# Reordered late sum-of-squares reduction for the final norm, spread over its three partial inputs and issued earlier on the tensor queue

A Trainium2 kernel in raw Bass, reviewed for correctness before it was run.

## The reference

~~~python
import jax, jax.numpy as jnp
from jax import lax
import numpy as np
D_MODEL = 1024
BATCH = 1
SEQ = 1024
DEPTH = 1
MEM_LEN = 256
D_MIX = D_MODEL
SB_HEAD_DIM = 64
SB_WIDTH = D_MIX // 2
SB_HEADS = SB_WIDTH // SB_HEAD_DIM
POOL_WIDTH = D_MIX - SB_WIDTH
POOL_WINDOWS = (2, 4, 8, 16)
POOL_GROUPS = len(POOL_WINDOWS)
POOL_GROUP_DIM = POOL_WIDTH // POOL_GROUPS
IN_COLS = 3 * SB_WIDTH + POOL_WIDTH
Q_BLOCK = 128
MEM_HEADS = 4
MEM_HEAD_DIM = D_MODEL // MEM_HEADS
D_FF = 256 * ((8 * D_MODEL // 3 + 255) // 256)
FFN_RESIDUAL_WEIGHT = 0.5
EPS = 1e-6
kernel_name = "hybrid_stickbreaking_pool_macaron_layer"
def rmsnorm(x, g):
    xf = x.astype(jnp.float32)
    xf = xf * lax.rsqrt(jnp.mean(xf * xf, axis=-1, keepdims=True) + EPS)
    return xf.astype(x.dtype) * g
def swiglu(h, w_gate, w_up, w_down):
    return (jax.nn.silu(h @ w_gate) * (h @ w_up)) @ w_down
def stick_breaking_attention(q, k, v):
    S = q.shape[2]
    scale = q.shape[-1] ** -0.5
    outs = []
    for i in range(S // Q_BLOCK):
        q0 = i * Q_BLOCK
        kv_len = q0 + Q_BLOCK
        q_blk = q[:, :, q0:kv_len]
        k_pre = k[:, :, :kv_len]
        v_pre = v[:, :, :kv_len]
        z = jnp.einsum("bhqd,bhkd->bhqk", q_blk, k_pre).astype(jnp.float32) * scale
        q_pos = q0 + jnp.arange(Q_BLOCK)
        k_pos = jnp.arange(kv_len)
        strict = k_pos[None, :] < q_pos[:, None]
        log_rest = jnp.where(strict, jax.nn.log_sigmoid(-z), 0.0)
        suffix = lax.cumsum(log_rest, axis=3, reverse=True) - log_rest
        a = jnp.where(strict, jnp.exp(jax.nn.log_sigmoid(z) + suffix), 0.0)
        outs.append(jnp.einsum("bhqk,bhkd->bhqd", a.astype(v.dtype), v_pre))
    return jnp.concatenate(outs, axis=2)
def causal_multiscale_pool(u):
    B, S, _ = u.shape
    uf = u.astype(jnp.float32).reshape(B, S, POOL_GROUPS, POOL_GROUP_DIM)
    cs = jnp.concatenate([jnp.zeros_like(uf[:, :1]), jnp.cumsum(uf, axis=1)], axis=1)
    pos = jnp.arange(S)
    pooled = []
    for g, w in enumerate(POOL_WINDOWS):
        hi = cs[:, 1:, g]
        lo = cs[:, jnp.maximum(pos + 1 - w, 0), g]
        count = jnp.minimum(pos + 1, w).astype(jnp.float32)
        pooled.append((hi - lo) / count[None, :, None])
    pooled = jnp.stack(pooled, axis=2)
    return (pooled - uf).astype(u.dtype)
def memory_cross_attention(h, mem_n, w_q, w_kv, w_o):
    B, S, _ = h.shape
    M = mem_n.shape[1]
    q = (h @ w_q).reshape(B, S, MEM_HEADS, MEM_HEAD_DIM)
    kv = (mem_n @ w_kv).reshape(B, M, 2, MEM_HEADS, MEM_HEAD_DIM)
    k, v = kv[:, :, 0], kv[:, :, 1]
    s = jnp.einsum("bshd,bmhd->bhsm", q, k).astype(jnp.float32) * (MEM_HEAD_DIM ** -0.5)
    p = jax.nn.softmax(s, axis=-1).astype(v.dtype)
    o = jnp.einsum("bhsm,bmhd->bshd", p, v).reshape(B, S, D_MODEL)
    return o @ w_o
def parallel_head_group_mixer(h, w_in, w_pool, pool_scale, w_out):
    B, S, _ = h.shape
    proj = h @ w_in
    q, k, v, u = jnp.split(proj, [SB_WIDTH, 2 * SB_WIDTH, 3 * SB_WIDTH], axis=-1)
    to_heads = lambda t: t.reshape(B, S, SB_HEADS, SB_HEAD_DIM).transpose(0, 2, 1, 3)
    o_sb = stick_breaking_attention(to_heads(q), to_heads(k), to_heads(v))
    o_sb = o_sb.transpose(0, 2, 1, 3).reshape(B, S, SB_WIDTH)
    pooled = causal_multiscale_pool(u)
    o_pool = jnp.einsum("bsgc,gcd->bsgd", pooled, w_pool).reshape(B, S, POOL_WIDTH) * pool_scale
    return jnp.concatenate([o_sb, o_pool], axis=-1) @ w_out
def setup_inputs(seed: int = 0) -> dict:
    key = jax.random.key(seed)
    ks = jax.random.split(key, 24)
    def dense(k, shape, fan_in):
        return jax.random.normal(k, shape, jnp.float32) * fan_in ** -0.5
    def gain(k, shape):
        return 1.0 + 0.02 * jax.random.normal(k, shape, jnp.float32)
    L, D = DEPTH, D_MODEL
    return {
        "x": jax.random.normal(ks[0], (BATCH, SEQ, D), jnp.float32),
        "mem": jax.random.normal(ks[1], (BATCH, MEM_LEN, D), jnp.float32),
        "ffn1_norm": gain(ks[2], (L, D)),
        "ffn1_w_gate": dense(ks[3], (L, D, D_FF), D),
        "ffn1_w_up": dense(ks[4], (L, D, D_FF), D),
        "ffn1_w_down": dense(ks[5], (L, D_FF, D), D_FF),
        "mix_norm": gain(ks[6], (L, D)),
        "w_in": dense(ks[7], (L, D, IN_COLS), D),
        "w_pool": dense(ks[8], (L, POOL_GROUPS, POOL_GROUP_DIM, POOL_GROUP_DIM), POOL_GROUP_DIM),
        "pool_scale": gain(ks[9], (L, POOL_WIDTH)),
        "w_out": dense(ks[10], (L, D_MIX, D), D_MIX),
        "mem_q_norm": gain(ks[11], (L, D)),
        "mem_kv_norm": gain(ks[12], (L, D)),
        "mem_w_q": dense(ks[13], (L, D, D), D),
        "mem_w_kv": dense(ks[14], (L, D, 2 * D), D),
        "mem_w_o": dense(ks[15], (L, D, D), D),
        "ffn2_norm": gain(ks[16], (L, D)),
        "ffn2_w_gate": dense(ks[17], (L, D, D_FF), D),
        "ffn2_w_up": dense(ks[18], (L, D, D_FF), D),
        "ffn2_w_down": dense(ks[19], (L, D_FF, D), D_FF),
        "final_norm": gain(ks[20], (D,)),
    }
def reference(x, mem, ffn1_norm, ffn1_w_gate, ffn1_w_up, ffn1_w_down, mix_norm, w_in, w_pool,
              pool_scale, w_out, mem_q_norm, mem_kv_norm, mem_w_q, mem_w_kv, mem_w_o,
              ffn2_norm, ffn2_w_gate, ffn2_w_up, ffn2_w_down, final_norm):
    for l in range(DEPTH):
        x = x + FFN_RESIDUAL_WEIGHT * swiglu(rmsnorm(x, ffn1_norm[l]), ffn1_w_gate[l], ffn1_w_up[l], ffn1_w_down[l])
        x = x + parallel_head_group_mixer(rmsnorm(x, mix_norm[l]), w_in[l], w_pool[l], pool_scale[l], w_out[l])
        x = x + memory_cross_attention(rmsnorm(x, mem_q_norm[l]), rmsnorm(mem, mem_kv_norm[l]),
                                       mem_w_q[l], mem_w_kv[l], mem_w_o[l])
        x = x + FFN_RESIDUAL_WEIGHT * swiglu(rmsnorm(x, ffn2_norm[l]), ffn2_w_gate[l], ffn2_w_up[l], ffn2_w_down[l])
    return rmsnorm(x, final_norm)
_drawn_inputs = setup_inputs
def setup_inputs(seed=0):
    import zlib
    import numpy as np
    out = dict(_drawn_inputs(seed))
    spreads = {}
    factors = {'ffn1_norm': 6.43,
     'mix_norm': 4.202,
     'pool_scale': 5.936,
     'mem_q_norm': 8.0,
     'mem_kv_norm': 8.0,
     'ffn2_norm': 22.798,
     'final_norm': 8.691}
    for name, (base, spread) in spreads.items():
        noise = np.random.default_rng([zlib.crc32(name.encode()), seed]).standard_normal(out[name].shape)
        drawn = base * np.exp(spread * noise) if base else spread * noise
        out[name] = __import__('jax').numpy.asarray(drawn.astype(out[name].dtype))
    for name, factor in factors.items():
        out[name] = (out[name] * factor).astype(out[name].dtype)
    return out
~~~

## The kernel before

This version passed the check below.

Parts that the change does not touch are left out, as marked.

~~~python
from contextlib import ExitStack
import concourse.bass as bass
from concourse import mybir
ALU = mybir.AluOpType
ACT = mybir.ActivationFunctionType
F32 = mybir.dt.float32
F32R = mybir.dt.float32r
AX_X = mybir.AxisListType.X
P = 128
HALF = 512
EPS = 1e-6
POOL_WINDOWS = (2, 4, 8, 16)
PAD = max(POOL_WINDOWS)
def layer_program(nc, x, mem, ffn1_norm, ffn1_w_gate, ffn1_w_up, ffn1_w_down, mix_norm, w_in, w_pool,
                  pool_scale, w_out, mem_q_norm, mem_kv_norm, mem_w_q, mem_w_kv, mem_w_o,
                  ffn2_norm, ffn2_w_gate, ffn2_w_up, ffn2_w_down, final_norm, out):
    _, SEQ, D = x.shape
    MEM = mem.shape[1]
    F = ffn1_w_gate.shape[2]
    DC = D // P
    TC = SEQ // P
    HT = HALF // P
    FC = F // P
    PAIRS = FC // 2
    MC = MEM // P
    SBW = D // 2
    HEADS = SBW // 64
    SB_SCALE = 64 ** -0.5
    MHEADS = 4
    HD = D // MHEADS // P
    MEM_SCALE = (D // MHEADS) ** -0.5
    NG = len(POOL_WINDOWS)
    PAIR_ORDER = (0, 3, 1, 2)
    AT_BLOCKS = 24
    AT_FIRST = {0: 16, 3: 0, 1: 16, 2: 0}
    assert D == 1024 and SEQ == 2 * HALF and PAIRS == 11 and MC == 2
    ctx = ExitStack()
    with ctx:
        def sb(name, shape, dt=F32, into=ctx):
            return into.enter_context(nc.sbuf_tensor(name, shape, dt))
        def sem(name):
            return ctx.enter_context(nc.semaphore(name))
        ARENA = 220
# ... lines 44 to 60 left out
        QC = DC // 2
# ... lines 62 to 64 left out
        ORDER = (1, 6, 7, 2, 5, 4, 3)
# ... lines 66 to 158 left out
        PLACES = len(pool_hi)
# ... lines 160 to 162 left out
        BETAS = 5
# ... lines 164 to 176 left out
        q_spill_hi = nc.dram_tensor("q_spill_hi", [SBW, SEQ], F32).ap()
        q_spill_lo = nc.dram_tensor("q_spill_lo", [SBW, SEQ], F32).ap()
        k_spill_hi = nc.dram_tensor("k_spill_hi", [SBW, SEQ], F32).ap()
        k_spill_lo = nc.dram_tensor("k_spill_lo", [SBW, SEQ], F32).ap()
        h_spill = nc.dram_tensor("h_spill", [2, F, HALF], F32).ap()
        ps = ctx.enter_context(nc.psum_tensor("ps", [P, 8, HALF], F32))
# ... lines 183 to 200 left out
        BLOCKS = ("A11", "B11", "A21", "A22", "B12", "B22", "A12", "B21")
# ... lines 202 to 204 left out
        GATE_W, UP_W, DOWN_W = ((ffn1_w_gate[0], ffn2_w_gate[0]), (ffn1_w_up[0], ffn2_w_up[0]),
                                (ffn1_w_down[0], ffn2_w_down[0]))
        NM = 2 * PAIRS
        MATS = NM - 2
        def nth_product(r, m, p):
            return 7 * (MATS * r + m - 2) + ORDER.index(p) + 1
        SUMS = (5, 6, 7, 3)
# ... lines 212 to 221 left out
        QUARTERS = ("c11", "c21", "c12", "c22")
        HOME = {"c11": "c11", "c21": "s6", "c12": "s1", "c22": "s7"}
# ... lines 224 to 232 left out
        NTH = {0: 0, 2: 1, 3: 2, 4: 3, 5: 4, 6: 5}
        TMADE, TSPLIT = ("T1", "T3", "T2", "T4"), ("T2", "T1", "T3", "T4")
        C_SLOT = {(0, 0, 0): 1, (0, 0, 1): 6, (0, 1, 0): 7, (0, 1, 1): 2,
                  (1, 0, 0): 5, (1, 0, 1): 4, (1, 1, 0): 3, (1, 1, 1): 8}
        C_BANK = {(0, 0, 0): 0, (0, 0, 1): 2, (1, 0, 0): 1, (1, 0, 1): 3,
                  (0, 1, 0): 4, (0, 1, 1): 5, (1, 1, 0): 6, (1, 1, 1): 2}
        FIRST_ORDER = (((0, 0), (1, 0), (0, 1), (1, 1)), ((0, 0), (0, 1), (1, 0), (1, 1)))
# ... lines 240 to 243 left out
        STEPS = 7 * PAIRS
        PRODUCTS = (1, 5, 6, 3, 7, 2, 4)
        USES = {1: ("A11", "B11", "A21"), 5: ("A21", "A22", "B12", "B11"), 6: ("A22", "A11", "B22", "B11"),
                3: ("A12", "A21", "B22"), 7: ("A11", "B22", "B12"), 2: ("A12", "B21"), 4: ("A22", "B21")}
        INTO = {1: (0, 1), 5: (1, 0), 6: (0, 0), 3: (0, 0), 7: (1, 0), 2: (0, 1), 4: (1, 1)}
        OPENS = (1, 5, 2)
        KH = (5, 6)
# ... lines 251 to 271 left out
        MADE = len(made_at)
# ... lines 273 to 304 left out
        TILE_ORDER = {12: (1, 0, 2, 3)}
# ... lines 306 to 309 left out
        ADDS_ALL = adds_before[14]
# ... lines 311 to 352 left out
        s_out = [sem("s_out0"), sem("s_out1")]
        s_late_sq, s_late_sum, s_late_two, s_late_tot = (
            sem("s_late_sq"), sem("s_late_sum"), sem("s_late_two"), sem("s_late_tot"))
        XN3_FIRST = DC - 1
        Y_BANK = (0, 2, 4, 6, 4, 6, 0, 2)
        LATE_SQ = (4, 5, 6, 7, 0, 1, 2, 3)
        LATE_BY_POOL, LATE_BANK = HT + 1, 3
        BC_BANK = (6, 7, 6, 3, 2, 3, 2, 7)
        TOT_BANK = {2: 0, 3: 1, 4: 0, 5: 1, 6: 0, 7: 1}
        X_BY_ACT, X_BY_DVE, X_BANKS = (6, 2, 7, 4, 5), (0, 1, 3), (1, 3, 4, 5)
        SQ_ORDER = {3: (5, 4, 6, 7, 0, 1, 2, 3)}
# ... lines 364 to 378 left out
        POOL_FIRST, POOL_AMONG = 4, ((0, 1), (1, 2), (2, 3), (3, 4))
        wi = w_in[0]
        A_TILES = [("q", 0), ("k", 0), ("u", 0), ("q", 1), ("u", 1), ("k", 1), ("u", 2), ("q", 2), ("u", 3),
# ... lines 382 to 411 left out
        A_PROJ = len(a_units)
# ... lines 413 to 439 left out
        B_STEPS = tiles("out0", 0, 1) + [("mem_rms",)] + tiles("out0", 1, 3) + [("memT",)] + tiles("out0", 3, DC)
# ... lines 441 to 458 left out
        B_TILES = [step for step in B_STEPS if step[0] == "tile"]
        b_tile = {step: n for n, step in enumerate(B_TILES)}
        ADDS = ("out0", "out1", "o0", "o1")
# ... lines 462 to 473 left out
        M = HEADS * TC
        W = M // 4
# ... lines 476 to 490 left out
        STILL_BANK = a_bank[A_PROJ + 4]
        TURN_BANKS = [b for b in (4, 5, 6) if b != STILL_BANK]
# ... lines 493 to 502 left out
        def turned(nth):
            m, first = turn_of[nth]
            if by_dve(m, first):
                return s_aT_dve, copied(m, True)
            return s_aT, sum(not by_dve(k, f) for k, f in turn_of[:nth + 1])
        def aT_part(buf, m, lo_, hi_):
# ... lines 509 to 511 left out
        STICK_LAG, TURN_LAG, VALUE_LAG, OUT_LAG = 1, 4, 9, 11
# ... lines 513 to 516 left out
        EARLY = {5: 0, 4: 1, 3: 2}
# ... lines 518 to 684 left out
        def _(pool):
# ... lines 686 to 792 left out
            total = sq_all[:, LATE_SQ[0], :]
            for n in range(1, LATE_BY_POOL):
                pool.wait_ge(s_late_sq, n + 1)
                if n > 1:
                    pool.wait_ge(s_late_sum, n - 1)
                pool.tensor_tensor(total, total, sq_all[:, LATE_SQ[n], :], ALU.add).then_inc(s_late_sum, 1)
        @block.tensor
        def _(pe):
            def three(to, w_hi, w_lo, m_hi, m_lo, first, last, joins=False):
                pe.matmul(to, w_lo, m_hi, start=first, stop=False, skip_group_check=joins)
                pe.matmul(to, w_hi, m_lo, start=False, stop=False, skip_group_check=joins)
                return pe.matmul(to, w_hi, m_hi, start=False, stop=last, skip_group_check=joins)
            def norm_tot(q):
                pe.wait_ge(s_ssq, DC * (q - 1))
# ... lines 807 to 811 left out
                for j in range(HT):
                    mm = pe.matmul(ps[:, TOT_BANK[q], 2 * j:2 * j + 2],
                                   sums_sq[q // 4][:, half * HALF + j * P:half * HALF + (j + 1) * P],
                                   ones[:, 0:2], start=True, stop=True)
                mm.then_inc(s_tot, 1)
            def norm_bc(q):
                pe.wait_ge(s_diag, q + 1)
                if q == 2:
                    pe.wait_ge(p2_add, added(0, 12, 1))
                pe.matmul(ps[:, BC_BANK[q], :], ones[:], diag[:], start=True, stop=True).then_inc(s_bc, 1)
            def pair(ways, ready, norm, together, between={}):
                def chunk(w, d):
# ... lines 824 to 895 left out
                right = RIGHT1[p]
                for c in range(QC):
                    if m == 2 and right[0] == "T":
                        pe.wait_ge(t_tlo, nth_t(r, right, c))
                    mm = three(ps[:, bank1(m, p), :], w_hi[p][:, c, :], w_lo[p][:, c, :],
                               t_hi[right][:, c, :], t_lo[right][:, c, :],
                               c == 0 and p in (1, 6, 7), c == QC - 1,
                               p not in (1, 6, 7))
                mm.then_inc(p1_done, 1)
            def first_pair(r):
                def chunk(which, half, i, d, start, stop):
                    j, c = divmod(d, QC)
                    slot = C_SLOT[which, i, j]
                    if half:
                        r_hi, r_lo = (t_hi["B22"], t_lo["B22"]) if j else (b12_hi, b12_lo)
                    else:
                        r_hi, r_lo = t_hi[("B11", "B21")[j]], t_lo[("B11", "B21")[j]]
                    return three(ps[:, C_BANK[which, half, i], :], w_hi[slot][:, c, :], w_lo[slot][:, c, :],
                                 r_hi[:, c, :], r_lo[:, c, :], start, stop)
                pe.wait_ge(c_wlo, 8 * r + 2)
                if r == 0:
                    pe.wait_ge(s_xt_a, X_BY_ACT.index(C_BANK[0, 0, 1]) + 1)
                for d in range(DC):
                    if d == QC:
                        pe.wait_ge(c_wlo, 8 * r + 4)
                    pe.wait_ge(s_xn, DC * NTH[6 * r] + d + 1)
                    for i in range(2):
                        mm = chunk(0, 0, i, d, d == 0, d == DC - 1)
                        if d == DC - 1:
                            mm.then_inc(c_done, 1)
                    if r == 0 and d == 5:
                        x_turns(0, 4)
                    elif r == 1 and d == 2:
                        norm_tot(7)
                    elif r == 1 and d == 5:
                        norm_bc(7)
                if r == 0:
                    pe.wait_ge(s_xt_a, X_BY_ACT.index(BC_BANK[1]) + 1)
                    norm_bc(1)
                    x_turns(4, DC)
                    pe.wait_ge(s_xt_a, len(X_BY_ACT) + DC)
                else:
                    pe.wait_ge(s_var, 8)
                for i in range(2):
                    pe.wait_ge(c_wlo, 8 * r + 6 + 2 * i)
                    for d in range(DC):
                        mm = chunk(1, 0, i, d, d == 0, d == DC - 1)
                    mm.then_inc(c_done, 1)
                for which in range(2):
                    for i in range(2):
                        if which and i:
                            pe.wait_ge(p1_silu, nth_quarter(r, 0, "c21"))
                        for c in range(QC):
                            pe.wait_ge(t_blo, 8 * r + c + 1)
                            mm = chunk(which, 1, i, c, c == 0, False)
                        mm.then_inc(c_prod, 1)
                for which in range(2):
                    for i in range(2):
                        for c in range(QC):
                            pe.wait_ge(t_blo, 8 * r + QC + c + 1)
                            mm = chunk(which, 1, i, QC + c, False, c == QC - 1)
                        mm.then_inc(c_done, 1)
            def step_down(r, e):
                g, p, kh, _, k = steps2[e]
                pe.wait_ge(p2_lo, 2 * (STEPS * r + e) + 2)
                for j in range(HT):
                    if k == 0 and on_group[g] is not None:
                        pe.wait_ge(p2_add, added(r, on_group[g], j))
                    elif e == 0:
                        if j < 3:
                            pe.wait_ge(p1_comb, nth_comb(r, NM - 2, "c12"))
                        else:
                            pe.wait_ge(p1_h, nth_quarter(r, PAIRS - 1, "c11"))
                    elif g == 1 and k == 0:
                        pe.wait_ge(p1_comb, nth_comb(r, NM - 1, "c12"))
                    if r == 0 and g == 13 and k == 0 and j == 0:
                        pe.wait_ge(s_var, 3)
                    if r == 1 and g == 13 and k == 0:
                        pe.wait_ge(s_y, 2)
                    blk = slice(j * P, (j + 1) * P)
                    three(ps[:, bank2(g, j), :], sr_hi[:, e % 4, blk], sr_lo[:, e % 4, blk],
                          tr_hi[:, e % 4, :], tr_lo[:, e % 4, :], k == 0 and p in OPENS, k == KH[kh] - 1,
                          p not in OPENS).then_inc(p2_step, 1)
            def ffn(r):
                first_pair(r)
                for m in range(2, NM):
                    for p in ORDER:
                        product(r, m, p)
                for e in range(STEPS):
                    step_down(r, e)
                    if r == 0 and e == 68:
                        norm_tot(2)
                    if r == 0 and e == 72:
                        norm_bc(2)
                    if r == 1 and e == 66:
                        y_turn(0)
                        y_turn(1)
                    if r == 1 and e == 72:
                        y_turn(2)
                        y_turn(3)
            def y_turn(t, parts=(0, 1)):
                if t < HT:
                    pe.wait_ge(p2_add, ADDS_ALL + adds_before[12 if t < 2 else 13])
                for part in parts:
                    for c in range(4 * part, 4 * part + 4):
                        mm = pe.transpose(ps[:, Y_BANK[t] + part, (c % 4) * P:(c % 4 + 1) * P],
                                          xT[:, c, t * P:(t + 1) * P], ident[:])
                if len(parts) == 2 or (parts == (0,)) == (t != TC - 1):
                    mm.then_inc(s_yT, 1)
            def late_sums():
                for j in range(HT):
                    for n in (0, LATE_BY_POOL, DC - 1):
                        mm = pe.matmul(ps[:, LATE_BANK, 2 * j:2 * j + 2],
                                       sq_all[:, LATE_SQ[n], j * P:(j + 1) * P], ones[:, 0:2],
                                       start=n == 0, stop=n == DC - 1)
                return mm
            pe.wait_ge(s_gains, 1)
            ffn(0)
            def a_emptied(k):
                if a_after[k]:
                    pe.wait_ge(a_free, a_after[k])
            for step in a_work:
                if step[0] == "pair":
                    _, half, k = step
                    if half == 0:
                        pe.wait_ge(p2_add, max(added(0, 12, 3), added(0, 12, 0)))
                    pair([(ps[:, a_bank[k + n], :], lambda d, n=n: wa_hi[:, n, d, :],
                           lambda d, n=n: wa_lo[:, n, d, :], a_out, half) for n in range(2)],
                         [(a_lo, 1), (a_lo, 2)], 2 + half, DC if half == 0 else DC // 2,
                         {4: [lambda: norm_tot(3)], 6: [lambda: norm_bc(3)]} if half == 0 else {})
                elif step[0] == "unit":
                    _, n, half, k = step
                    pe.wait_ge(a_lo, n + 1)
                    a_emptied(k)
                    for d in range(DC):
                        mm = three(ps[:, a_bank[k], :], wa_hi[:, n % 2, d, :], wa_lo[:, n % 2, d, :],
                                   a_hi_t[half][:, d, :], a_lo_t[half][:, d, :], d == 0, d == DC - 1)
                    mm.then_inc(a_out, 1)
                else:
                    _, n, k = step
                    j = A_TILES[n][1]
                    pe.wait_ge(a_lo, n + 1)
                    for t in range(TC):
                        if j == 0:
                            a_emptied(k + t)
                        for e in range(2):
                            d = 2 * j + e
                            tt = slice(t % HT * P, (t % HT + 1) * P)
                            mm = three(ps[:, a_bank[k + t], :], a_hi_t[t // HT][:, d, tt], a_lo_t[t // HT][:, d, tt],
                                       v_wide(wa_hi, n % 2)[:, e], v_wide(wa_lo, n % 2)[:, e],
                                       d == 0, d == DC - 1)
                        if j == 3:
                            mm.then_inc(a_out, 1)
                    if j < 3:
                        mm.then_inc(a_half, 1)
            pe.wait_ge(s_wp, 1)
            def pool_map(k):
                _, g, half = a_units[k]
                a_emptied(k)
                pe.wait_ge(s_pl, k - A_PROJ + 1)
                three(ps[:, a_bank[k], :], wp_hi[:, g, :], wp_lo[:, g, :],
                      pool_hi[(k - A_PROJ) % PLACES], pool_lo[(k - A_PROJ) % PLACES], True, True).then_inc(a_out, 1)
            for k in pool_first:
                pool_map(k)
            def scores(m):
                h, i = tile_at(m)
                slot, g = (h // 2 + 1) % 2, h % 2
                if m % (2 * TC) in (0, 2):
                    pe.wait_ge(s_stack[slot][g], 96 * (h // 4 + 1))
                queries = q_stack[slot][:, g, i * P:(i + 1) * P]
                if z_free_after[m]:
                    pe.wait_ge(s_sig, 2 * z_free_after[m])
                n = (i + 1) * P
                for lo in range(0, n, HALF):
                    keys = slice(lo, min(n, lo + HALF))
                    z = ps[:, z_bank[m][0] + lo // HALF, 0:keys.stop - lo]
                    pe.matmul(z, queries, k_lo2[slot][:, g, keys], start=True, stop=False)
                    if keys.stop == n:
                        pe.matmul(ps[:, z_bank[m][0] + lo // HALF, i * P - lo:n - lo], ident_r, neg,
                                  start=False, stop=False)
                    mm = pe.matmul(z, queries, k_hi2[slot][:, g, keys], start=False, stop=True)
                mm.then_inc(s_z, 1)
            def turn(m):
                pe.wait_ge(s_a, m + 1)
                for nth, bank, first, end in turns(m):
                    if nth >= 2:
                        pe.wait_ge(*turned(nth - 2))
                    for j in range(first, end):
                        mm = pe.transpose(ps[:, bank, (j - first) * P:(j - first + 1) * P],
                                          beta[m % BETAS][:, j * P:(j + 1) * P], ident[:])
                    mm.then_inc(s_aT_ps, 1)
            def values(w, part):
                hp, b = group_at(w)
                if part == 0:
                    pe.wait_ge(s_aT, copied(4 * w + 3, False))
                    if b >= 2:
                        pe.wait_ge(s_aT_dve, copied(4 * w + 3, True))
                    if w:
                        pe.wait_ge(s_o_free, w)
                n = 2 * b + 2
                for j in range(part * n // 2, (part + 1) * n // 2):
                    lo = P if j == n - 1 else 0
                    for g in range(2):
                        o = ps[64 * g:64 * (g + 1), 7, (w % 2) * 2 * P:(w % 2 + 1) * 2 * P]
                        mm = pe.matmul(o[:, lo:], v_all[:, j, hp * P + 64 * g:hp * P + 64 * (g + 1)],
                                       aT[:, AT_FIRST[b] + g * n + j, lo:], start=j == 0, stop=j == n - 1)
                if part:
                    mm.then_inc(s_o, 1)
            def tile(step):
                k = b_first[step]
                _, kind, j = step
                n = b_tile[step]
                pe.wait_ge(b_lo, n + 1)
                if kind == "mk" and j == 0:
                    pe.wait_ge(s_memT, DC)
                if kind == "o0" and j == 0:
                    pe.wait_ge(b_free, b_first[pv_step(MHEADS - 1)] + HD)
                if kind == "o1" and j == 0:
                    pe.wait_ge(b_free, b_first[pv_step(2 * MHEADS - 2)] + HD)
                if kind == "mv":
                    for t in range(MC):
                        if j % 2 == 0:
                            pe.wait_ge(b_free, k + t - 3)
                        for e in range(DC // 2):
                            d = DC // 2 * (j % 2) + e
                            tt = slice(t * P, (t + 1) * P)
                            mm = three(ps[:, 4 + (k + t) % 4, 0:2 * P], memT_hi[:, d, tt], memT_lo[:, d, tt],
                                       wide(wb_hi, n % 2)[:, e], wide(wb_lo, n % 2)[:, e],
                                       d == 0, d == DC - 1)
                        if j % 2:
                            mm.then_inc(b_out, 1)
                    if j % 2 == 0:
                        mm.then_inc(b_half, 1)
                    return
                if k >= 4:
                    pe.wait_ge(b_free, k - 3)
                bank = ps[:, 4 + k % 4, :]
                order = [*range(DC // 2, DC), *range(DC // 2)] if kind == "out0" else range(DC)
                for d in order:
                    ends = d == order[0], d == order[-1]
                    if n < 2 and d == DC // 2 - 1:
                        pe.wait_ge(s_o_free, W - 1 + n)
                    if kind == "o1" and j == 0 and d == HD * (MHEADS - 1):
                        pe.wait_ge(b_free, b_first[pv_step(2 * MHEADS - 1)] + HD)
                    if kind == "mk":
                        mm = three(bank[:, 0:MEM], wb_hi[:, n % 2, d, :], wb_lo[:, n % 2, d, :],
                                   memT_hi[:, d, :], memT_lo[:, d, :], *ends)
                        continue
                    half = int(kind[-1])
                    if kind in ("q0", "q1") and j == 0:
                        pe.wait_ge(s_xn, DC * NTH[4 + half] + d + 1)
                    mm = three(bank, wb_hi[:, n % 2, d, :], wb_lo[:, n % 2, d, :],
                               a_hi_t[half][:, d, :], a_lo_t[half][:, d, :], *ends)
                mm.then_inc(b_out, 1)
            pe.wait_ge(a_free, z_banks_free)
            pe.wait_ge(s_neg, 2)
            pe.wait_ge(s_ident_r, 1)
            for s in range(M + OUT_LAG):
                if s < M:
                    scores(s)
                if s < len(pool_among):
                    for k in pool_among[s]:
                        pool_map(k)
                if s == TURN_LAG:
                    pe.wait_ge(a_free, len(a_units))
                if 0 <= s - TURN_LAG < M:
                    turn(s - TURN_LAG)
                if s == M + 4:
                    pe.wait_ge(s_scan, M)
                    tile(B_STEPS[0])
                if VALUE_LAG <= s < M + VALUE_LAG and (s - VALUE_LAG) % 4 < 2:
                    values(*divmod(s - VALUE_LAG, 4))
            pe.wait_ge(s_aT, copied(M - 1, False))
            pe.wait_ge(s_aT_dve, copied(M - 1, True))
            pe.wait_ge(s_o_free, W - 4)
            for step in B_STEPS:
                k = b_first[step]
                if step[0] == "tile":
                    if step != B_STEPS[0]:
                        tile(step)
                elif step[0] == "memT":
                    pe.wait_ge(s_mem_scaled, MC)
                    for c in range(DC):
                        for t in range(MC):
                            mm = pe.transpose(ps[:, c // 2, c % 2 * MEM + t * P:c % 2 * MEM + (t + 1) * P],
                                              mem_rows[:, t, c * P:(c + 1) * P], ident[:])
                        mm.then_inc(s_memT_ps, 1)
                elif step[0] == "tot":
                    if step[1] == 4:
                        pe.wait_ge(s_memT_tmp, DC)
                    norm_tot(step[1])
                elif step[0] == "bc":
                    norm_bc(step[1])
                elif step[0] == "S":
                    _, half, h = step
                    w = half * MHEADS + h
                    pe.wait_ge(b_free, b_first[("tile", f"q{half}", HD * (h + 1) - 1)] + 1)
                    if w >= 1:
                        pe.wait_ge(s_exp, HT * w)
                    for t in range(HT):
                        tt = slice(t * P, (t + 1) * P)
                        for e in range(HD):
                            c = HD * h + e
                            mm = three(ps[:, t // 2, (t % 2) * MEM:(t % 2 + 1) * MEM],
                                       mq_hi[:, c, tt], mq_lo[:, c, tt], mk_hi[:, c, :], mk_lo[:, c, :],
                                       e == 0, e == HD - 1)
                    mm.then_inc(s_S, 1)
                elif step[0] == "T":
                    _, half, h = step
                    w = half * MHEADS + h
                    pe.wait_ge(s_prob, w + 1)
                    if w >= 1:
                        pe.wait_ge(s_pT, w)
                    for m in range(MC):
                        for t in range(HT):
                            mm = pe.transpose(ps[:, 2 + m, t * P:(t + 1) * P],
                                              prob[:, w % 2, t, m * P:(m + 1) * P], ident[:])
                    mm.then_inc(s_pT_ps, 1)
                elif step[0] == "PV":
                    _, half, h = step
                    w = half * MHEADS + h
                    pe.wait_ge(s_pT, w + 1)
                    for e in range(HD):
                        pe.wait_ge(b_free, k - 3)
                        ch = slice((HD * h + e) * P, (HD * h + e + 1) * P)
                        for m in range(MC):
                            mm = three(ps[:, 4 + k % 4, :], mv_hi[:, m, ch], mv_lo[:, m, ch],
                                       pT_hi[:, m, :], pT_lo[:, m, :], m == 0, m == MC - 1)
                        mm.then_inc(b_out, 1)
                        k += 1
            ffn(1)
            for t in (4, 5):
                pe.wait_ge(s_y, t - 1)
                y_turn(t, (1,))
            pe.wait_ge(p2_add, added(1, 13, 1))
            y_turn(6, (1,))
            pe.wait_ge(p2_add, 2 * ADDS_ALL)
            y_turn(4, (0,))
            pe.wait_ge(s_late_sum, LATE_BY_POOL - 1)
            pe.wait_ge(s_late_two, 1)
            pe.wait_ge(s_late_sq, DC)
            late_sums().then_inc(s_late_tot, 1)
            y_turn(5, (0,))
            y_turn(6, (0,))
            y_turn(7, (0,))
            pe.wait_ge(s_fvar, HT + 1)
            y_turn(7, (1,))
        @block.scalar
        def _(act):
            def copy(to, src, scale=1.0):
                return act.activation(to, src, ACT.Copy, scale=scale)
            def square(q, c):
                nth = DC * (q - 2) + c
                if nth >= 2:
                    act.wait_ge(s_ssq, nth - 1)
                chunk = SQ_ORDER[q][c] if q in SQ_ORDER else c
                act.activation(squares[q // 4][:, nth % 2], xT[:, chunk, tok(q % 2)], ACT.Square).then_inc(s_sq, 1)
            def norm_std(q):
                act.wait_ge(s_var, q + 1)
                act.activation(std[:, q, :], var[:, q, :], ACT.Sqrt).then_inc(s_std, 1)
            def xn_hi(q, c):
                act.wait_ge(s_xn_tmp, DC * NTH[q] + c + 1)
                if q in (0, 6):
                    copy(t_hi["B11" if c < QC else "B21"][:, c % QC, :], b_keep[0][:, c, :]).then_inc(s_xn_hi, 1)
                else:
                    copy(a_hi_t[q % 2][:, c, :], xn_tmp[:, c % 2]).then_inc(s_xn_hi, 1)
            def weight_hi(r, m, p):
                if p in (1, 2, 4):
                    act.wait_ge(p1_in[m % 2], 32 * (PAIRS * r + m // 2 + 1))
                    src = wide_block(raw_block(m, p))
                else:
                    act.wait_ge(p1_sum, nth_sum(r, m, p))
                    src = st_at(m, p)
                if m > 2:
                    act.wait_ge(p1_done, nth_product(r, m - 1, p))
                copy(wide_block(w_hi[p][:]), src).then_inc(p1_whi, 1)
            def first_hi(r, which, n):
                i, j = FIRST_ORDER[which][n]
                act.wait_ge(p1_in[which], 32 * (PAIRS * r + 1))
                copy(wide_block(w_hi[C_SLOT[which, i, j]][:]),
                     wide_block(raw_in[which][:, i, QC * j:QC * (j + 1), :])).then_inc(c_whi, 1)
            def second_hi(r, n):
                act.wait_ge(t_b, 8 * r + n + 1)
                to = b12_hi if n < QC else t_hi["B22"]
                copy(to[:, n % QC, :], b_keep[1][:, n, :]).then_inc(t_bhi, 1)
            def right_hi(r, c, k):
                act.wait_ge(t_sum, 16 * r + 4 * c + 4)
                if k == "T4":
                    act.wait_ge(c_prod, 4 * (r + 1))
                copy(t_hi[k][:, c, :], t_tmp[c % 2][k][:]).then_inc(t_thi, 1)
            def entry(r):
                silu(r, 0, "c11")
                silu(r, 0, "c21")
                for n in range(DC):
                    second_hi(r, n)
                for c in range(QC):
                    for k in TSPLIT:
                        if (c, k) == (0, "T4"):
                            act.wait_ge(c_prod, 4 * r + 1)
                            weight_hi(r, 2, 1)
                        right_hi(r, c, k)
                    if c == 2:
                        silu(r, 0, "c12")
                        weight_hi(r, 2, 6)
                        weight_hi(r, 2, 7)
                        silu(r, 0, "c22")
                act.wait_ge(c_done, nth_first(r, 0, 1, 1))
                weight_hi(r, 2, 2)
                weight_hi(r, 2, 5)
                act.wait_ge(c_done, nth_first(r, 1, 1, 0))
                weight_hi(r, 2, 4)
            def copy_out(r, m, p, k):
                t = m // 2
                if k == "s65":
                    if m >= 4:
                        act.wait_ge(p1_fold, nth_fold(r, m, "c22") - 6)
                    else:
                        act.wait_ge(t_tlo, 16 * (r + 1))
                else:
                    quarter = {"s1": "c12", "s6": "c21", "s7": "c22"}[k]
                    if m % 2:
                        act.wait_ge(p1_store[QUARTERS.index(quarter)], 16 * (PAIRS * r + t))
                    else:
                        act.wait_ge(p1_h, nth_quarter(r, t - 1, quarter))
                act.wait_ge(p1_done, nth_product(r, m, p))
                copy(made_in[m % 2][k][:], ps[:, bank1(m, p), :]).then_inc(p1_copy, 1)
            def silu(r, t, k):
                to = made_in[0][HOME[k]][:]
                m = 2 * t
                if t == 0:
                    half, i = divmod(QUARTERS.index(k), 2)
                    act.wait_ge(c_done, nth_first(r, 0, half, i))
                    act.activation(to, ps[:, C_BANK[0, half, i], :], ACT.Silu).then_inc(p1_silu, 1)
                elif k == "c11":
                    act.wait_ge(p1_h, nth_quarter(r, t - 1, k))
                    act.wait_ge(p1_done, nth_product(r, m, 2))
                    act.activation(to, ps[:, bank1(m, 2), :], ACT.Silu).then_inc(p1_silu, 1)
                else:
                    if k == "c22":
                        act.wait_ge(p1_fold, nth_fold(r, m, k))
                    else:
                        act.wait_ge(p1_comb, nth_comb(r, m, k))
                    act.activation(to, to, ACT.Silu).then_inc(p1_silu, 1)
            def split_hi(r, e):
                if e >= 4:
                    act.wait_ge(p2_step, stepped(r, e - 4))
                elif e == 0:
                    act.wait_ge(p1_wlo, 7 * MATS * (r + 1))
                src, ready = side_a(r, e)
                act.wait_ge(*ready)
                copy(sr_hi[:, e % 4, :], src).then_inc(p2_hi, 1)
                src, ready = side_b(r, e)
# ... lines 1348 to 1632 left out
            for n, c in enumerate(LATE_SQ):
                act.wait_ge(p2_add, added(1, 12 + n // HT, n % HT))
                act.activation(sq_all[:, c, :], xT[:, c, tok(1)], ACT.Square).then_inc(s_late_sq, 1)
            act.wait_ge(s_fvar, HT + 1)
            act.activation(fstat[:, 2, HT:TC], fstat[:, 1, HT:TC], ACT.Sqrt).then_inc(s_fstd, 1)
        @block.vector
        def _(dve):
# ... lines 1640 to 2148 left out
            for j, into in ADDS_2[13]:
                add(1, 13, j, into)
            dve.wait_ge(s_late_sq, DC - 1)
            two = sq_all[:, LATE_SQ[LATE_BY_POOL], :]
            dve.tensor_tensor(two, two, sq_all[:, LATE_SQ[LATE_BY_POOL + 1], :], ALU.add).then_inc(s_late_two, 1)
            dve.wait_ge(s_late_tot, 1)
            dve.tensor_scalar(fstat[:, 1, HT:TC], ps[:, LATE_BANK, 0:2 * HT:2], 1.0 / D, EPS, ALU.mult,
                              ALU.add).then_inc(s_fvar, 1)
# ... lines 2157 to 2165 left out
_INS = ["x", "mem", "ffn1_norm", "ffn1_w_gate", "ffn1_w_up", "ffn1_w_down", "mix_norm", "w_in", "w_pool",
        "pool_scale", "w_out", "mem_q_norm", "mem_kv_norm", "mem_w_q", "mem_w_kv", "mem_w_o",
        "ffn2_norm", "ffn2_w_gate", "ffn2_w_up", "ffn2_w_down", "final_norm"]
def kernel(**inputs):
# ... lines 2170 to 2174 left out
    for name in _INS:
        a = np.ascontiguousarray(inputs[name])
        arrays[f"in_{name}"] = a
        args.append(nc.dram_tensor(f"in_{name}", a.shape, mybir.dt.from_np(a.dtype), kind="ExternalInput").ap())
    shape = arrays["in_x"].shape
    args.append(nc.dram_tensor("out_y", shape, F32, kind="ExternalOutput").ap())
# ... lines 2181 to 2184 left out
~~~

## The change

The variance of the last token half is formed by three groups of matmuls against `ones`, fed by a pool partial sum, a vector partial sum and one raw square. The change makes the partial sum the outer loop, so each set of four matmuls starts as soon as its own input is ready. The whole reduction now sits ahead of the remaining output transposes, which shortens the path to `s_fvar`. One `start` opens the bank, and the other three column pairs rely on the cleared written-bits to overwrite.

~~~diff
--- before.py
+++ after.py
@@ -1002,13 +1002,20 @@
                                           xT[:, c, t * P:(t + 1) * P], ident[:])
                 if len(parts) == 2 or (parts == (0,)) == (t != TC - 1):
                     mm.then_inc(s_yT, 1)
             def late_sums():
-                for j in range(HT):
-                    for n in (0, LATE_BY_POOL, DC - 1):
+                for n in (0, LATE_BY_POOL, DC - 1):
+                    if n == 0:
+                        pe.wait_ge(s_late_sum, LATE_BY_POOL - 1)
+                    elif n == LATE_BY_POOL:
+                        pe.wait_ge(s_late_two, 1)
+                    else:
+                        pe.wait_ge(s_late_sq, DC)
+                    for j in range(HT):
                         mm = pe.matmul(ps[:, LATE_BANK, 2 * j:2 * j + 2],
                                        sq_all[:, LATE_SQ[n], j * P:(j + 1) * P], ones[:, 0:2],
-                                       start=n == 0, stop=n == DC - 1)
+                                       start=n == 0 and j == 0, stop=n == DC - 1,
+                                       skip_group_check=True)
                 return mm
             pe.wait_ge(s_gains, 1)
             ffn(0)
             def a_emptied(k):
@@ -1228,14 +1235,11 @@
                 pe.wait_ge(s_y, t - 1)
                 y_turn(t, (1,))
             pe.wait_ge(p2_add, added(1, 13, 1))
             y_turn(6, (1,))
+            late_sums().then_inc(s_late_tot, 1)
             pe.wait_ge(p2_add, 2 * ADDS_ALL)
             y_turn(4, (0,))
-            pe.wait_ge(s_late_sum, LATE_BY_POOL - 1)
-            pe.wait_ge(s_late_two, 1)
-            pe.wait_ge(s_late_sq, DC)
-            late_sums().then_inc(s_late_tot, 1)
             y_turn(5, (0,))
             y_turn(6, (0,))
             y_turn(7, (0,))
             pe.wait_ge(s_fvar, HT + 1)
~~~

## The check

The check is the build for the chip, then a run in the instruction-level simulator with its race detector on. The run must end, and the outputs must be finite and agree with the reference within bounds. The ways it can end:

A. it passes
B. a data race: two accesses to the same memory (SBUF, PSUM or DRAM) that nothing orders, a PSUM bank conflict among them
C. a semaphore race: a wait that different increments can meet, or an increment or clear that is not ordered with a wait and can change what the wait sees
D. deadlock or hang: instructions wait on each other for ever, whether the build finds the cycle, the simulator stops, or the run times out
E. NaN or inf turns up in an output or on the way
F. wrong values: finite, but they differ from the reference by more than the check allows
G. a read of memory that was never written or still holds another tile's data, or an access out of bounds
H. the build refuses the kernel: no space, an operand or instruction that the hardware rules do not allow, or a check of the builder such as low-precision accumulation
I. the chip stops the program with an error

## The review, before the run

**PSUM bank 3, riskiest.** `late_sums` writes `ps[:, LATE_BANK, ...]` with `LATE_BANK = 3`. Its earlier users are `y_turn(1)` (banks 2 and 3) and group 13 of the second FFN's down projection.

Group 13 must live in banks 0..3. It waits `s_y` for 2, that is for `y_turn(0)` and `y_turn(1)`, which fill banks 0..3. `y_turn(2)` and `y_turn(3)` fill banks 4..7 at `e == 72`, in the middle of group 13.

The vector engine empties group 13 with `for j, into in ADDS_2[13]: add(1, 13, j, into)`, signalling `p2_add`. Before the change, `pe.wait_ge(p2_add, 2 * ADDS_ALL)` stood ahead of `late_sums`, so every bank had been read. Now `late_sums` stands ahead of that wait.

What still holds back its first matmul:
- `pe.wait_ge(p2_add, added(1, 13, 1))` covers tiles 0 and 1.
- `pe.wait_ge(s_late_sum, LATE_BY_POOL - 1)` asks for 4. The pool's fourth add waits for `s_late_sq` 5. The fifth square (n = 4) waits for `added(1, 13, 0)`, which is tile 0 only.

Neither covers tiles 2 and 3. `s_late_two` would cover them, because the vector engine issues that add after all of group 13's adds. It guards only the second round, `n == LATE_BY_POOL`; the n = 0 round has already written bank 3.

`bank2` is left out of the listing. `y_turn(6, (1,))` writes bank 1 behind `added(1, 13, 1)`, and the wait for bank 0's norm total is at `j == 0`. Both suggest tile j in bank j, so bank 3 is tile 3. Group 12 does look permuted: bank 6 is guarded by `added(0, 12, 1)`. A permutation putting bank 3 in tile 0 or 1 would make the move safe.

Timing gives no shelter. After tile 0's add, one 512-column square and one pool add take roughly 2 µs. Three more vector adds out of PSUM take about the same. The tensor engine can therefore overwrite columns 0..7 while the vector engine has yet to read tile 3, or is reading it. Nothing orders the two, and they share a bank and all quadrants.

**Accumulation flags.** `start` is set only for n = 0, j = 0. The Trainium skill's PSUM page says such a matmul clears the written-bits of the whole 2 KiB bank in the quadrants written. Column pairs j = 1..3 then overwrite at n = 0 and add at n = 5 and n = 7. The columns are disjoint and all 128 partitions are written, so this is sound. `skip_group_check=True` already serves joined groups elsewhere.

**Operands.** n = 0 reads chunk 4 after four pool adds. n = 5 reads chunk 1 after `s_late_two`. n = 7 reads chunk 3 after `s_late_sq` 8. All are ordered.

**Counts.** The pool posts 4 on `s_late_sum`, the vector engine 1 on `s_late_two`, and the scalar engine 8 on `s_late_sq`. `s_late_tot` gets one increment on the last matmul; in-order completion covers all twelve.

**Deadlock.** `late_sums` now precedes `y_turn(4, (0,))`. In the shown code the squares need only `p2_add`, the pool needs squares, and the vector engine needs adds and squares before `s_late_tot`. None needs a later transpose, so there is no cycle.

**Other uses of bank 3.** `y_turn(1)` was read before `s_y` reached 2, and the tensor queue has since waited for 4. `y_turn(7, (1,))` still waits `s_fvar` for `HT + 1`, after the vector engine's read of the totals. Both are safe.

**Numerics and build.** The same three terms are added per column in the same order. Shapes and dtypes are unchanged.

Least trust: the n = 0 round's write to bank 3 against the vector engine's add of group 13's last tiles.

Chances: A 19%, B 72%, C 1%, D 2%, E 1%, F 3%, G 1%, H 1%, I 0%.

Forecast: B.

## The result

The version failed with a data race.

~~~text
PsumBankConflict: PSUM bank conflict (core 0): PE WRITE(ps) and the earlier DVE READ(ps) both use PSUM bank 3, partitions 0-31, and nothing orders them: the earlier instruction is DVE instruction #1776 and engine PE is only synchronized with DVE instructions through #1774. Two engines may not access one 2048-byte PSUM bank within the same 32-partition quadrant at the same time, reads included and whether or not their bytes overlap (here partitions 0-127 on DVE and 0-127 on PE): the bank is one single-ported RAM per partition and the hardware does not arbitrate. On trn2 the NEFF runs to completion and NRT reports TRAINIUM_NC_ERROR_TYPE_PSUM_COLLISION (NRT_EXEC_COMPLETED_WITH_ERR, code 1004), a colliding read can return corrupted data and a colliding Activation or DVE write is mostly dropped; measured for every pairing of a PE write, an Activation read or write and a DVE read or write in one block, clean across quadrants and across banks. Order the two with a semaphore wait, or put them on different banks. (neuron-cc's scheduler fences such pairs, in a pass concourse does not run; Tile serializes the accesses to each PSUM bank.)
Prior Instruction I-20638 : DVE TensorScalarPtr wait:S[p2_add]>=88 out=[dt.float32@xT_set+3584:[[8192, 128], [1, 512]]] in=[dt.float32@ps_set+1536:[[4096, 128], [1, 512]], 0.5, dt.float32@xT_set+3584:[[8192, 128], [1, 512]]] op0=AluOpType.mult reverse0=False op1=AluOpType.add reverse1=False apply_transpose=False is_tensor_scalar_addr=False is_scalar_tensor_tensor=True is_tensor_tensor_scan=False negate_second_output=False  update:S[p2_add]++1
Current Instruction I-12757 :  PE Matmult wait:S[s_late_sum]>=4 out=[dt.float32@ps_set+1536:[[4096, 128], [1, 2]]] in=[dt.float32@ones_set:[[128, 128], [1, 2]], dt.float32@sq_all_set+2048:[[4096, 128], [1, 128]]] start_tensor_calc=True stop_tensor_calc=False tile_size=(128, 128) tile_position=(0, 0) 
~~~

## The repair

A later version passed the same check. Against the failing version:

~~~diff
--- before.py
+++ after.py
@@ -350,19 +350,19 @@
         s_pT_ps, s_pT_hi, s_pT = sem("s_pT_ps"), sem("s_pT_hi"), sem("s_pT")
         s_fin_in, s_yT, s_ysq, s_fvar, s_fchain, s_fstd, s_y = (
             sem("s_fin_in"), sem("s_yT"), sem("s_ysq"), sem("s_fvar"), sem("s_fchain"), sem("s_fstd"), sem("s_y"))
         s_out = [sem("s_out0"), sem("s_out1")]
         s_late_sq, s_late_sum, s_late_two, s_late_tot = (
             sem("s_late_sq"), sem("s_late_sum"), sem("s_late_two"), sem("s_late_tot"))
         XN3_FIRST = DC - 1
         Y_BANK = (0, 2, 4, 6, 4, 6, 0, 2)
         LATE_SQ = (4, 5, 6, 7, 0, 1, 2, 3)
-        LATE_BY_POOL, LATE_BANK = HT + 1, 3
+        LATE_BY_POOL, LATE_BANK = HT + 1, 2
         BC_BANK = (6, 7, 6, 3, 2, 3, 2, 7)
         TOT_BANK = {2: 0, 3: 1, 4: 0, 5: 1, 6: 0, 7: 1}
         X_BY_ACT, X_BY_DVE, X_BANKS = (6, 2, 7, 4, 5), (0, 1, 3), (1, 3, 4, 5)
         SQ_ORDER = {3: (5, 4, 6, 7, 0, 1, 2, 3)}
         def tok(half):
             return slice(half * HALF, (half + 1) * HALF)
         def cols(w, n):
             return w[:, n * P:(n + 1) * P].rearrange("(c p) m -> p c m", p=P)
         def wide_cols(w, n):
@@ -994,19 +994,19 @@
                         y_turn(2)
                         y_turn(3)
             def y_turn(t, parts=(0, 1)):
                 if t < HT:
                     pe.wait_ge(p2_add, ADDS_ALL + adds_before[12 if t < 2 else 13])
                 for part in parts:
                     for c in range(4 * part, 4 * part + 4):
                         mm = pe.transpose(ps[:, Y_BANK[t] + part, (c % 4) * P:(c % 4 + 1) * P],
                                           xT[:, c, t * P:(t + 1) * P], ident[:])
-                if len(parts) == 2 or (parts == (0,)) == (t != TC - 1):
+                if 0 in parts:
                     mm.then_inc(s_yT, 1)
             def late_sums():
                 for n in (0, LATE_BY_POOL, DC - 1):
                     if n == 0:
                         pe.wait_ge(s_late_sum, LATE_BY_POOL - 1)
                     elif n == LATE_BY_POOL:
                         pe.wait_ge(s_late_two, 1)
                     else:
                         pe.wait_ge(s_late_sq, DC)
@@ -1230,26 +1230,27 @@
                                        pT_hi[:, m, :], pT_lo[:, m, :], m == 0, m == MC - 1)
                         mm.then_inc(b_out, 1)
                         k += 1
             ffn(1)
             for t in (4, 5):
                 pe.wait_ge(s_y, t - 1)
                 y_turn(t, (1,))
             pe.wait_ge(p2_add, added(1, 13, 1))
             y_turn(6, (1,))
+            pe.wait_ge(p2_add, added(1, 13, 2))
             late_sums().then_inc(s_late_tot, 1)
             pe.wait_ge(p2_add, 2 * ADDS_ALL)
             y_turn(4, (0,))
             y_turn(5, (0,))
             y_turn(6, (0,))
+            y_turn(7, (1,))
+            pe.wait_ge(s_fvar, HT + 1)
             y_turn(7, (0,))
-            pe.wait_ge(s_fvar, HT + 1)
-            y_turn(7, (1,))
         @block.scalar
         def _(act):
             def copy(to, src, scale=1.0):
                 return act.activation(to, src, ACT.Copy, scale=scale)
             def square(q, c):
                 nth = DC * (q - 2) + c
                 if nth >= 2:
                     act.wait_ge(s_ssq, nth - 1)
                 chunk = SQ_ORDER[q][c] if q in SQ_ORDER else c
~~~

## Which parts matter

Each of these was run through the same check:

- the repair without its part at lines 1003 to 1003 (from `if len(parts) == 2 or (parts == (0,)) == (t != TC - 1):`) of the failing version: failed with a data race ("PsumBankConflict: PSUM bank conflict (core 0): DVE READ(ps) and the earlier PE WRITE(ps) both use PSUM bank 2, partitions 0-31, and nothing orders them: the earlier instruction is PE instruction #9165 and engine DVE is only synchronized with PE instructions through #9161. Two engines may not access one 2048-byte PSUM bank within the same 32-partition quadrant at the same time, reads included and whether or not their bytes overlap (here partitions 0-127 on PE and 0-127 on DVE): the bank is one single-ported RAM per partition and the hardware does not arbi")
- the repair without its part at lines 1244 to 1246 (from `y_turn(7, (0,))`) of the failing version: failed with a data race ("PsumBankConflict: PSUM bank conflict (core 0): DVE READ(ps) and the earlier PE WRITE(ps) both use PSUM bank 2, partitions 0-31, and nothing orders them: the earlier instruction is PE instruction #9161 and engine DVE is only synchronized with PE instructions through #9145. Two engines may not access one 2048-byte PSUM bank within the same 32-partition quadrant at the same time, reads included and whether or not their bytes overlap (here partitions 0-127 on PE and 0-127 on DVE): the bank is one single-ported RAM per partition and the hardware does not arbi")
- only the part of the repair at lines 359 to 359 (from `LATE_BY_POOL, LATE_BANK = HT + 1, 3`) of the failing version: failed with a data race, as before
- only the part of the repair at lines 1003 to 1003 (from `if len(parts) == 2 or (parts == (0,)) == (t != TC - 1):`) of the failing version: failed with a data race, as before
- only the part of the repair at lines 1239 to 1239 (from `late_sums().then_inc(s_late_tot, 1)`) of the failing version: failed with a data race, as before
- only the part of the repair at lines 1244 to 1246 (from `y_turn(7, (0,))`) of the failing version: failed with a data race, as before

## Why

**The fault.** The change moves `late_sums()` above `pe.wait_ge(p2_add, 2 * ADDS_ALL)`, but the totals still go to `LATE_BANK = 3`. That bank holds a tile of the second FFN's last accumulation group until the vector engine has added it into `xT`.

The tool's two instructions fix the place:
- The earlier one is a DVE `TensorScalarPtr` reading `ps_set+1536`. At 512 fp32 per bank this is bank 3.
- It writes `xT_set+3584`. With 1024 columns per chunk, 3584 is chunk 3, second half. `LATE_SQ[7]` is 3, and its square waits `added(1, 13, 3)`, so the read is group 13's tile 3.
- The later one is a matmul that waits `S[s_late_sum]>=4`, writes `ps_set+1536` and reads `sq_all_set+2048`. Slot 2048 / 512 = 4 is `LATE_SQ[0]`, so this is the n = 0, j = 0 matmul, the first of the twelve.

Ahead of that matmul the tensor queue has only two relevant waits:
- `added(1, 13, 1)` reaches tile 1's add.
- `s_late_sum` 4 is posted by a pool add that needs the fifth square, which waits for `added(1, 13, 0)`.

Neither reaches tile 3. The message says that PE is synchronized through DVE #1774 while the read is #1776, which fits tile 1 and tile 3 with one add per tile. `s_late_two` follows all of group 13's adds, but it guards only the second round, which is too late. Before the change, the wait for all adds stood ahead of every one of these matmuls.

**The repair.** Two lines act on this fault together. `LATE_BANK = 2` moves the totals off tile 3's bank. `pe.wait_ge(p2_add, added(1, 13, 2))` then orders the first write after tile 2's add, which by the same tile-to-bank pattern reads bank 2. Neither line alone passed: each single-part run still raced, though the run with the bank line alone also lacked the reorder described below.

The new bank creates an obligation. `Y_BANK[7]` is 2, so `y_turn(7, (0,))` now writes the bank of the totals, and `y_turn(7, (1,))` no longer does. Hence part 1 goes first, and part 0 waits for `s_fvar`.
- Without that reorder the run raced in bank 2, with PE #9161 against #9145. The gap of 16 equals four `y_turn` halves of four transposes between the last total matmul and the end of `y_turn(7, (0,))`. The DVE read is then the one of the totals.

The increment must follow the last half, so the condition becomes `if 0 in parts:`.
- Without that line, `s_yT` rises after part 1. The run raced with #9165 against #9161, which are the four transposes of part 0 that the DVE did not wait for.

These two parts do not touch the original race. The runs show that the bank move needs them. They are real ordering, not a silencing of the check.

The loop interchange, the single `start` and `skip_group_check=True` stay in the passing version, so none of them is a fault by itself.

**Not settled.** The repair without the bank line, or without the new wait, was not run. A smaller repair keeps bank 3 and puts `pe.wait_ge(p2_add, 2 * ADDS_ALL)` back ahead of `late_sums()`, at the cost of the earlier start (not run).

## On a chip

It could do harm whenever the timing overlaps: the Trainium skill's page "PSUM — Partial Sum Buffer" says that a TensorE write and a VectorE read in one bank and quadrant raise `PSUM_COLLISION` (status 1004), and that the read can return wrong data. By the code, a matmul that ran wholly before the add would also replace the first columns of tile 3 (eight over the n = 0 round) with partial totals, which would then be scaled by 0.5 and added into `xT`.

## The review in hindsight

The review forecast B and named the right pair: the n = 0 round's write to bank 3 against the vector engine's add of group 13's last tiles.

The deciding step was to list what still stood before the first matmul once the wait for all adds had moved behind it. It resolved `s_late_sum` 4 backwards through the pool add and the fifth square to tile 0 only, and noticed that `s_late_two` guards the second round and not the first.

The definition of `bank2` is in a part left out. The review inferred "tile j in bank j" from `y_turn(6, (1,))` and the `j == 0` wait, and said what would overturn the inference. The tool's offsets, bank 3 and `xT` chunk 3, confirm it for tile 3. No real flaw shows in the part that led to the forecast.

## What to carry to other kernels

When a step is moved earlier on a queue, list the waits it has passed and ask which of them also protected its output bank, not only its inputs. Trace each remaining wait back to the last read of that bank, and check the first write rather than a later round. When the cure moves the result to another bank, check that bank's earlier reads, its next writer and the semaphore that announces that writer: here the bank move raced again without the reordered transposes, and again without the moved increment.
